# A change to a kernel

A Trainium2 kernel in raw Bass. Each change is traced through the code before it is run; then its result is given, and at the end why.

## The inputs

From the reference program:

~~~python
D_MODEL = 1024
BATCH = 1
SEQ = 512
DEPTH = 1
HEAD_DIM = 64
NSA_HEADS = 8
NSA_GROUPS = 2
NSA_REP = NSA_HEADS // NSA_GROUPS
CMP_BLOCK = 32
CMP_STRIDE = 16
CMP_HIDDEN = 256
SEL_BLOCK = 64
SEL_TOPK = 16
NSA_WINDOW = 512
NSA_QBLOCK = 128
SWA_HEADS = 8
SWA_KV_HEADS = 2
SWA_REP = SWA_HEADS // SWA_KV_HEADS
SWA_WINDOW = 128
SWA_QBLOCK = 128
D_FF = 4 * D_MODEL
NUM_BUCKETS = 32
MAX_DISTANCE = 1024
N_BIAS_HEADS = NSA_HEADS + SWA_HEADS
RMS_EPS = 1e-6
NSA_Q_DIM = NSA_HEADS * HEAD_DIM
NSA_KV_DIM = NSA_GROUPS * HEAD_DIM
SWA_Q_DIM = SWA_HEADS * HEAD_DIM
SWA_KV_DIM = SWA_KV_HEADS * HEAD_DIM
IN_SIZES = (NSA_Q_DIM,) + (NSA_KV_DIM,) * 6 + (3 * NSA_HEADS, SWA_Q_DIM, SWA_KV_DIM, SWA_KV_DIM, D_MODEL, D_MODEL)
IN_DIM = int(sum(IN_SIZES))
IN_OFFSETS = tuple(int(o) for o in np.cumsum(IN_SIZES)[:-1])
DEPTH_2 = 2
GRID_W = 64
CTX_LEN = 256
A_HEADS = D_MODEL // (2 * HEAD_DIM)
A_WIDTH = A_HEADS * 2 * HEAD_DIM
A_IN_WIDTH = 4 * A_WIDTH
B_KV_HEADS = 4
def setup_inputs(seed=0):
    out = dict(first_inputs(seed))
    for name, value in second_inputs(seed + 1).items():
        if name != "x":
            out[name + "_2"] = value
    return out
def setup_inputs(seed=0):
    import zlib
    import numpy as np
    out = dict(_drawn_inputs(seed))
    spreads = {}
    factors = {'attn_sinks': 8.0,
     'b_mod_2': 7.546,
     'norm_g_2': 7.92,
     'a_lambda_q1_2': 8.0,
     'a_lambda_k1_2': 200.0,
     'a_lambda_q2_2': 3.334,
     'a_lambda_k2_2': 2.982,
     'a_subln_g_2': 8.0,
     'b_sink_2': 8.0,
     'final_g_2': 20.784}
    for name, (base, spread) in spreads.items():
        noise = np.random.default_rng([zlib.crc32(name.encode()), seed]).standard_normal(out[name].shape)
        drawn = base * np.exp(spread * noise) if base else spread * noise
        out[name] = jnp.asarray(drawn.astype(out[name].dtype))
    for name, factor in factors.items():
        out[name] = (out[name] * factor).astype(out[name].dtype)
    return out
~~~

## The kernel

This version passes the check below. Parts that the changes do not touch are left out, as marked.

~~~python
from contextlib import ExitStack
import concourse.bass as bass
from concourse import mybir
F32 = mybir.dt.float32
F32R = mybir.dt.float32r
ALU = mybir.AluOpType
ACT = mybir.ActivationFunctionType
AX = mybir.AxisListType
P = 128
D = 1024
KT = D // P
S = 512
C = 256
SC = S + C
QT = S // P
HD = 64
REP = 4
NCMP = 31
# ... lines 19 to 22 left out
BIG = 1e30
GELU_C = 0.7978845608028654
RAW = 4
MRAW = 4
SPL = 2
BUCKETS = 32
TBL = 640
N_ATT = 25
N_G = 16
# ... lines 32 to 37 left out
U_ATT = 0
U_G = U_ATT + N_ATT
U_UP = U_G + N_G
U_OUT = U_UP + N_UP
U_MLP = U_OUT + N_OUT
U_A = U_MLP + N_MLP
U_AO = U_A + N_A
# ... lines 45 to 50 stand in the diff
    base = 16512
    KB = 1024
    with ExitStack() as ctx:
        def at(name, kb, shape, dt=F32):
            return nc.alloc_sbuf_tensor_at(name, shape, dt, offset=base + int(kb * KB))
        def sem(name):
            return ctx.enter_context(nc.semaphore(name))
        raw = at("raw", 0, [P, RAW, KT, P])
        w_h = at("w_h", 16, [P, SPL, KT, P], F32R)
        w_l = at("w_l", 24, [P, SPL, KT, P], F32R)
        x1h = at("x1h", 32, [P, KT, S], F32R)
        x1l = at("x1l", 48, [P, KT, S], F32R)
# ... lines 63 to 66 left out
        ident = at("ident", c0, [P, P])
        ones = at("ones", c0 + 0.5, [P, P])
        small = at("small", c0 + 1, [P, 896])
        rstd = at("rstd", c0 + 4.5, [P, SC])
# ... lines 71 to 78 left out
        gains = sm(56).rearrange("p (g k) -> p g k", g=7)
        bmod = sm(48)
# ... lines 81 to 83 left out
        lamv = sm(4)
        lamp = sm(2)
        lame = sm(2)
        lam = sm(1)
        subg = sm(1)
# ... lines 89 to 99 left out
        tick = sm(3)
        mulx = sm(32).rearrange("p (l v k) -> p l v k", l=2, v=2)
        assert o_[0] <= 896
        q_n = at("q_n", 64, [P, REP, S])
        q_s = at("q_s", 72, [P, REP, S])
        k_all = at("k_all", 80, [P, 3, S])
        v_all = at("v_all", 86, [P, 3, QT, P])
        gate = at("gate", 92, [P, QT, P])
        strip_s = at("strip_s", 94, [P, 8, 256])
        kcmp = at("kcmp", 102, [P, 32])
        vcmp = at("vcmp", 102.25, [P, 2, HD])
        cmask = at("cmask", 102.75, [P, QT, NCMP])
        strip_n = at("strip_n", z, [P, 8, S])
        sb1 = [at("sb1_0", z + 16, [P, REP, S]), at("sb1_1", z + 24, [P, REP, S]), at("sb1_2", z + 72, [P, REP, S])]
        vT = at("vT", z + 32, [P, 4, S])
# ... lines 115 to 117 left out
        xin = at("xin", z + 40, [P, KT, S])
        xn = at("xn", z + 56, [P, 2, SC])
        FW = 3 * 256 + 8
        fh = at("fh", z + 16, [P, 2, FW], F32R)
        fl = at("fl", z + 16 + 6.25, [P, 2, FW], F32R)
        g0 = z + 72
        hid = at("hid", g0, [P, 4, 2 * NCMP])
        gl1 = at("gl1", g0 + 1, [P, 4, 2 * NCMP])
        gl2 = at("gl2", g0 + 2, [P, 4, 2 * NCMP])
        gl3 = at("gl3", g0 + 3, [P, 4, 2 * NCMP])
        hbias = at("hbias", g0 + 4, [P, 4])
        w2 = at("w2", g0 + 4.25, [P, 2, 2, HD])
        pos = at("pos", g0 + 5.25, [P, 2, 16])
        brow = at("brow", g0 + 5.5, [16, TBL])
        onehot = at("onehot", g0 + 8, [34, TBL])
        blhs = at("blhs", g0 + 10.5, [34, 16])
# ... lines 134 to 137 left out
        g_stage = at("g_stage", z + 80, [P, 3, S])
# ... lines 139 to 172 left out
                at("b_sb2", 64, [P, REP, 640])]
        b_vT = at("b_vT", z + 64, [P, 2, SC])
        ot = at("ot", z + 80.5, [P, S])
        xo = at("xo", z, [P, KT, S])
# ... lines 177 to 189 stand in the diff
        strips_in = sem("strips_in")
        x_in = [sem("x_in0"), sem("x_in1")]
        tab_in = sem("tab_in")
        ctx_in = sem("ctx_in")
# ... lines 194 to 204 left out
        def done(ins):
            Own.n += 1
            ins.then_inc(v_self, 1)
        def settle(v):
            v.wait_ge(v_self, Own.n)
        def split_high(act, u, i=None, step=0):
            if u >= U_END and i is None:
                return
            v = lambda c: c if i is None else i * step + c
            assert step % RAW == 0
            act.wait_ge(raw_in[u % RAW], 16 * (u // RAW + 1) if i is None else i * (16 * step // RAW) + 16 * (u // RAW + 1))
            if u >= SPL:
                act.wait_ge(unit, v(u - SPL + 1))
            nc.scalar.activation(w_h[:, u % SPL], raw[:, u % RAW], ACT.Copy).then_inc(w_hi, 1)
        def load_unit(sp, u, src, i=None, step=0):
            if u >= RAW:
                sp.wait_ge(w_lo, u - RAW + 1 if i is None else i * step + (u - RAW + 1))
            sp.dma_start(raw[:, u % RAW], src).then_inc(raw_in[u % RAW], 16)
        def products(u, parts, k0=0, k1=KT, first=True, last=True):
            for k in range(k0, k1):
                for wi, w in ((0, w_h), (1, w_l)):
                    for o, xh, xl in parts:
                        mm = nc.tensor.matmul(o, w[:, u % SPL, k], xh(k), start=(first and k == k0 and wi == 0),
                                              stop=(last and k == k1 - 1 and wi == 1))
                    if wi == 0:
                        for o, xh, xl in parts:
                            mm = nc.tensor.matmul(o, w[:, u % SPL, k], xl(k), start=False, stop=False)
            return mm
        def split_ready(pe, u, i=None, step=0):
            pe.wait_ge(w_lo, u + 1 if i is None else i * step + (u + 1))
        def unit_done(eng, u, i=None, step=0):
            eng.wait_ge(unit, u + 1 if i is None else i * step + (u + 1))
        NORM_SEMS = ["src", "sq", "add", "mm", "ln", "r", "t", "hi", "lo"]
        class Norm:
            sems = {n: sem("norm_" + n) for n in NORM_SEMS}
            ends = dict.fromkeys(NORM_SEMS, 0)
            def __init__(self, **counts):
                self.base = dict(Norm.ends)
                for n in NORM_SEMS:
                    Norm.ends[n] += counts.get(n, 1 if n in ("mm", "ln", "r") else 8)
                self.src, self.sq, self.add, self.mm, self.ln, self.r, self.t, self.hi, self.lo = \
                    [Norm.sems[n] for n in NORM_SEMS]
            def wait(self, eng, name, count):
                eng.wait_ge(Norm.sems[name], self.base[name] + count)
        def square_tile(act, nm, k, src, n):
            if k >= 2:
                nm.wait(act, "add", k - 1)
            nc.scalar.activation(sq[:, k % 2, 0:n], src, ACT.Square).then_inc(nm.sq, 1)
        def add_square(v, nm, k, n):
            nm.wait(v, "sq", k + 1)
            if k == 0:
                nc.vector.tensor_copy(sqsum[:, 0:n], sq[:, 0, 0:n]).then_inc(nm.add, 1)
            else:
                nm.wait(v, "add", k)
                nc.vector.tensor_tensor(sqsum[:, 0:n], sqsum[:, 0:n], sq[:, k % 2, 0:n], ALU.add).then_inc(nm.add, 1)
        def sum_features(pe, nm, n, bank, added=KT):
            nm.wait(pe, "add", added)
            mm = nc.tensor.matmul(ps[:, bank, 0:min(n, S)], ones[:], sqsum[:, 0:min(n, S)], start=True, stop=True)
            if n > S:
                mm = nc.tensor.matmul(ps[:, bank + 1, 0:n - S], ones[:], sqsum[:, S:n], start=True, stop=True)
            mm.then_inc(nm.mm, 1)
        def make_rstd(act, nm, n, bank):
            nm.wait(act, "mm", 1)
            src = ps[:, bank:bank + 2].rearrange("p b c -> p (b c)")[:, 0:n]
            nc.scalar.activation(rstd[:, 0:n], src, ACT.Ln, bias=eps_t[:], scale=1.0 / D).then_inc(nm.ln, 1)
# ... lines 270 to 276 stand in the diff
        nm3b = Norm()
        nm4 = Norm(src=0)
        nm5 = Norm(src=0, hi=0, lo=0)
        cvec = sem("cvec")
        res_free = sem("res_free")
        f_hi = sem("f_hi")
        f_lo = sem("f_lo")
        th_a = sem("th_a")
        gel = sem("gel")
        gel_t = sem("gel_t")
        pr_mm = sem("pr_mm")
        pr_ev = sem("pr_ev")
        up_free = sem("up_free")
# ... lines 290 to 295 stand in the diff
        up_hi = sem("up_hi")
        wo_free = [sem(f"wo_free{i}") for i in range(3)]
        wo_f = [sem(f"wo_f{i}") for i in range(3)]
        ml_relu = sem("ml_relu")
# ... lines 300 to 308 left out
        ha = {n: sem("ha_" + n) for n in
              ["q", "k", "v", "g", "gt", "rope", "ro", "vt", "ve", "s", "m", "e", "a", "t", "te", "pv", "sq", "st",
               "ln", "r", "o", "hi", "lo", "w", "c", "on"]}
# ... lines 312 to 512 left out
        def steps1():
            out = []
            for g in range(2):
                gs = slice(g * HD, (g + 1) * HD)
                for i in range(QT):
                    qs = slice(i * P, (i + 1) * P)
                    n = (i + 1) * P
                    dst = (o1h[gs, 0:REP, qs], o1l[gs, 0:REP, qs])
                    gcol = lambda b, g=g, i=i: gate[:, i, g * 12 + b:g * 12 + b + 12:3]
                    q = lambda r, gs=gs, qs=qs: q_n[gs, r, qs]
                    for kind in (0, 1):
                        out.append(dict(q=q, k=[(0, k_all[gs, kind, 0:n])], kstart=[True], off=0, keys=n,
# ... lines 525 to 527 left out
                                        first=(kind == 0), last=False, dst=dst, gate=gcol(1 + kind), sink=None,
# ... lines 529 to 533 left out
            for g in range(2):
                gs = slice(g * HD, (g + 1) * HD)
                for i in range(QT):
                    qs = slice(i * P, (i + 1) * P)
                    lo = max(i - 1, 0)
                    n = (i + 1 - lo) * P
                    out.append(dict(q=lambda r, gs=gs, qs=qs: q_s[gs, r, qs],
# ... lines 541 to 544 left out
                                    first=True, last=True, dst=(o1h[gs, REP:8, qs], o1l[gs, REP:8, qs]), gate=None,
                                    sink=g * REP, clamp=False))
            return out
        def steps2():
            out = []
            for kh in range(4):
# ... lines 551 to 553 left out
                for i in range(QT):
                    qs = slice(i * P, (i + 1) * P)
                    lo, hi = max(i - 1, 0), min(i + 2, QT)
# ... lines 557 to 559 left out
                    out.append(dict(q=lambda r, gs=gs, qs=qs, kt=kt: b_q[gs, kt * REP + r, qs],
                                    k=[(C, b_k[gs, kt, S:SC]), (S, b_k[gs, kt, lo * P:hi * P])], kstart=[True, True],
                                    off=C, keys=C + n, bias=lambda r, mask=mask: mask,
                                    blocks=[(j * P, P) for j in range(2 + hi - lo)],
                                    v=[b_v[:, QT + j, kh * HD:(kh + 1) * HD] for j in range(2)]
                                    + [b_v[:, j, kh * HD:(kh + 1) * HD] for j in range(lo, hi)],
                                    first=True, last=True,
                                    dst=(x1h[gs, ts, qs], x1l[gs, ts, qs], b_g[gs, ts, qs], o_view(ot[gs, :])),
                                    gate=None, sink=8 + kh * REP, clamp=False))
            return out
        A1 = Attn("at1", steps1(), 4, 512, sb1, pt1, 3, dict(act=fin1_act, dve=fin1_dve))
        A2 = Attn("at2", steps2(), 2, 1024, b_sb, b_pt, 3, dict(act=fin2_act, dve=fin2_dve))
        A2.k2 = sem("at2_hi")
        def gate_tiles(pe, x):
            for y in (2 * x, 2 * x + 1):
                j, k = divmod(y, KT)
                u = U_G + j
# ... lines 577 to 583 stand in the diff
                    mm.then_inc(unit, 1)
        def gate_out(act, x):
            if x % 4 != 3:
# ... lines 587 to 618 stand in the diff
            for j in range(RAW):
                load_unit(sp, U_UP + j, t["w_up"][j])
            begin_after(sp, "nsa")
            for i in range(3):
                sp.wait_ge(g_out[i], 16 * len(range(i, N_G, 3)))
            sp.dma_start(tg_parts[0][:, 0:2], gates[0:2].rearrange("m p h s -> p m h s")).then_inc(gate_in[0], 16)
            sp.dma_start(tg_parts[0][:, 2:4], gates[2:4].rearrange("m p h s -> p m h s")).then_inc(gate_in[1], 16)
            for i in (1, 2):
                sp.dma_start(tg_parts[i][:], gates[2 * i + 2:2 * i + 4].rearrange("m p h s -> p m h s")).then_inc(gate_in[1], 16)
            for j in range(RAW, N_UP):
                load_unit(sp, U_UP + j, t["w_up"][j])
            sp.dma_start(hc[:, :, 0:S], t["xT"]).then_inc(x_in[0], 16)
            sp.dma_start(hc[:, :, S:SC], t["ctxT"]).then_inc(ctx_in, 16)
            with sp.Fori(0, 2) as i:
# ... lines 633 to 646 left out
            with sp.Fori(0, 2) as i:
                for j in range(4):
                    load_unit(sp, U_BO + j, t["w_bo"][bass.ds(i * 4 + j, 1)].rearrange("o p k m -> p (o k) m"), i, 4)
            for k in range(KT):
                nm5.wait(sp, "t", k + 1)
                sp.dma_start(out[:, k], xo[:, k]).then_inc(out_done, 16)
            sp.wait_ge(out_done, 16 * KT)
        @block.gpsimd
        def _(g):
            def low(u, i=None):
                g.wait_ge(w_hi, u + 1 if i is None else i * 4 + (u + 1))
                nc.gpsimd.tensor_tensor(w_l[:, u % SPL], raw[:, u % RAW], w_h[:, u % SPL].bitcast(F32),
                                        ALU.subtract).then_inc(w_lo, 1)
            head = U_END % 4
            for u in range(head):
                low(u)
# ... lines 663 to 669 stand in the diff
            pe.wait_ge(boot, 1)
            nc.tensor.matmul(ps[0:16, 6, :], blhs[:], onehot[:, 0:512], start=True, stop=True)
# ... lines 672 to 717 stand in the diff
                mm.then_inc(pr_mm, 1)
            end_phase(pe, "prep")
            begin_after(pe, "prep")
            attn_pe(pe, A1)
            for x in range(A1.blk[-1], N_G * KT // 2):
                gate_tiles(pe, x)
            end_phase(pe, "nsa")
            begin_after(pe, "nsa")
            for m in range(N_UP):
# ... lines 727 to 730 left out
                products(U_UP + m, [(ps[:, b], lambda k: o1h[:, k, :], lambda k: o1l[:, k, :])], 0, 4)
                products(U_UP + m, [(ps[:, b + 1], lambda k: o1h[:, k, :], lambda k: o1l[:, k, :])], 4, 8).then_inc(unit, 1)
# ... lines 733 to 757 left out
            with pe.Fori(0, 4) as i:
                for j in range(16):
# ... lines 760 to 762 left out
                    if j == 0:
                        for k in range(KT):
                            nm2b.wait(pe, "lo", k + 1)
                            mm = products(u, [(ps[:, 0], lambda k: x1h[:, k, :], lambda k: x1l[:, k, :])], k, k + 1,
                                          first=(k == 0), last=(k == KT - 1))
# ... lines 768 to 873 left out
            for u in range(N_B):
# ... lines 875 to 880 left out
                if u == 0:
                    for k in range(KT):
                        nm4.wait(pe, "lo", k + 1)
                        mm = products(U_B, parts, k, k + 1, first=(k == 0), last=(k == KT - 1))
                    mm.then_inc(unit, 1)
                else:
                    products(U_B + u, parts).then_inc(unit, 1)
                if u == 13:
                    for n in range(2):
                        if n:
                            pe.wait_ge(hb["ve"], 1)
                        for b in range(6):
                            mm = nc.tensor.transpose(ps[:, 4 + b // 4, (b % 4) * P:(b % 4 + 1) * P],
                                                     b_vT[:, n, b * P:(b + 1) * P], ident[:])
# ... lines 895 to 900 left out
            out_products(2, U_BO, x1h, x1l, False)
            sum_features(pe, nm5, S, 4)
        @block.scalar
        def _(act):
# ... lines 905 to 946 stand in the diff
            begin_after(act, "nsa")
            for m in range(N_UP):
                unit_done(act, U_UP + m)
                split_high(act, U_UP + m + 2)
                act.wait_ge(up_y, m + 1)
                nc.scalar.activation(y1h[:, m, :], ty[:, m % 2, :], ACT.Copy).then_inc(up_hi, 1)
            end_phase(act, "up")
            begin_after(act, "up")
            act.dma_start(crow[:].rearrange("p v k -> p (v k)"), bass.AP(t["crow"].tensor, 0, [[0, P], [1, 2 * D]])
                          ).then_inc(crow_in, 16)
            with act.Fori(0, 2) as i:
                for j in range(4):
                    unit_done(act, U_OUT + j, i, 4)
                    split_high(act, U_OUT + j + 2, i, 4)
                    nc.scalar.activation(f_t[:, bass.ds(i * 4 + j, 1), :].rearrange("p a s -> p (a s)"), ps[:, j % 2],
                                         ACT.Copy).then_inc(wo_f[0], 1)
                    nm2a.wait(act, "add", i * 4 + (j + 1))
# ... lines 964 to 970 left out
            nc.scalar.activation(ctanh[:], crow[:], ACT.Tanh, scale=0.5).then_inc(c_tanh, 1)
# ... lines 972 to 1005 left out
            def shifted(nm, l):
                for k in range(KT):
                    nm.wait(act, "t", k + 1)
                    for w, a, b in ((0, 0, S), (1, S, SC)):
                        ins = nc.scalar.activation(x2h[:, k, a:b], xn2[:, k % 2, a:b], ACT.Identity,
# ... lines 1011 to 1017 left out
            def take(head, j, ahead):
                i, c = head
                unit_done(act, U_A + 4 * c + j, i, 8)
                src = pair(0)[:, 0:SC]
# ... lines 1022 to 1094 left out
            for u in range(N_B):
# ... lines 1096 to 1100 left out
                elif u < 10:
                    nc.scalar.activation(b_k[:, u - 8, :], pair(b)[:, 0:SC], ACT.Copy).then_inc(hb["free"], 1)
                elif u < 12:
                    nc.scalar.activation(b_vT[:, u - 10, :], pair(b)[:, 0:SC], ACT.Copy).then_inc(hb["free"], 1)
                else:
                    nc.scalar.activation(b_g[:, u - 12, :], ps[:, 2 * b], ACT.Tanh, scale=0.5).then_inc(hb["gt"], 1)
# ... lines 1107 to 1113 left out
            for j in range(N_OUT):
                if j < N_OUT - 2:
                    unit_done(act, U_BO + j)
                    split_high(act, U_BO + j + 2)
# ... lines 1118 to 1121 left out
        def _(v):
            nc.vector.memset(ones[:], 1.0)
            nc.vector.memset(eps_t, EPS)
            nc.vector.memset(seps_t, SUB_EPS)
            nc.vector.memset(zero, 0.0)
# ... lines 1127 to 1145 stand in the diff
                if k >= 2:
                    nm.wait(v, "lo", k - 1)
                nc.vector.scalar_tensor_tensor(out=dst_t(k), in0=src, scalar=gain, in1=rstd[:, 0:n],
                                               op0=ALU.mult, op1=ALU.mult).then_inc(nm.t, 1)
            def lowed(nm, k, dst_t, lo_dst, hi_src):
                nm.wait(v, "hi", k + 1)
                nc.vector.tensor_tensor(lo_dst(k), dst_t(k), hi_src(k).bitcast(F32), ALU.subtract).then_inc(nm.lo, 1)
            def norm_tiles(nm, src, gain, dst_t, lo_dst, hi_src, n):
                nm.wait(v, "r", 1)
                for k in range(KT):
                    normed(nm, k, src(k), gain(k), dst_t, n)
# ... lines 1157 to 1230 stand in the diff
                    nc.vector.tensor_copy(v_all[:, n].rearrange("p t d -> p (t d)"), ps[:, 4 + n])
                else:
# ... lines 1233 to 1240 stand in the diff
                b = m % 2
                if m == 0:
                    v.wait_ge(gate_in[0], 16)
                if m == 2:
                    v.wait_ge(gate_in[1], 48)
                unit_done(v, U_UP + m)
                for h in range(2):
                    ins = nc.vector.scalar_tensor_tensor(out=tg[m][:, h, :], in0=tg[m][:, h, :], scalar=1.0,
                                                         in1=ps[:, 2 * b + h], op0=ALU.add, op1=ALU.mult)
                    ins.then_inc(up_v, 1)
                v.wait_ge(up_v, 3 * m + 2)
                nc.vector.tensor_tensor(tg[m][:, 0, :], tg[m][:, 0, :], tg[m][:, 1, :], ALU.add).then_inc(up_v, 1)
                v.wait_ge(up_v, 3 * m + 3)
                nc.vector.tensor_scalar(ty[:, b, :], tg[m][:, 0, :], 0.5, None, ALU.mult).then_inc(up_y, 1)
                v.wait_ge(up_hi, m + 1)
                nc.vector.tensor_tensor(y1l[:, m, :], ty[:, b, :], y1h[:, m, :].bitcast(F32), ALU.subtract).then_inc(up_free, 1)
            end_phase(v, "up")
            begin_after(v, "up")
            nc.vector.memset(sqsum[:, 0:S], 0.0).then_inc(nm2a.add, 2)
            nm2a.wait(v, "add", 2)
            v.drain().then_inc(wo_free[0], 2)
            with v.Fori(0, 2) as i:
                for j in range(4):
                    v.wait_ge(wo_free[0], i * 4 + (j + 3))
                    nm2a.wait(v, "add", i * 4 + (j + 2))
# ... lines 1266 to 1293 left out
            with v.Fori(0, 4) as i:
                for j in range(16):
# ... lines 1296 to 1307 left out
                    if j % 4 != 3:
# ... lines 1309 to 1311 left out
                        for w in range(2):
                            v.wait_ge(mod_mul, i * 24 + (2 * c + w + 2))
                            nc.vector.memset(tick[:, w:w + 1], 0.0)
                            nc.vector.tensor_tensor_reduce(
                                out=terms[:], in0=mraw[:, c % MRAW].rearrange("p k m -> p (k m)"), in1=crow[:, w, :],
                                scale=0.5, scalar=0.0, op0=ALU.mult, op1=ALU.add,
# ... lines 1318 to 1441 left out
                nc.vector.tensor_tensor(x2l[:, k, :], o2[:, k, :], x2h[:, k, :].bitcast(F32), ALU.subtract).then_inc(ha["lo"], 1)
# ... lines 1443 to 1492 left out
    onehot = np.zeros((34, TBL), f)
    onehot[bucket, np.arange(TBL)] = -1.0
    onehot[32] = np.where(dist >= 0, 0.0, BIG)
    onehot[33] = np.where((dist >= 0) & (dist < 128), 0.0, BIG)
    selrows = np.zeros((2, 16), f)
# ... lines 1498 to 1501 left out
    cmask = np.where(np.arange(NCMP)[None, None, :] * 16 + 31 <= tq[:, :, None], 0.0, BIG).astype(f)
# ... lines 1503 to 1512 left out
    return dict(ident=np.eye(P, dtype=f), onehot=onehot, selrows=selrows, cmask=cmask, bm0=bm0, bm1=bm1,
                cos=np.concatenate([cos, cos], 0), sin=np.concatenate([sin, sin], 0))
# ... lines 1515 to 1533 left out
    w_att = [_units(w_in[:, 512:768])[:, 0]]
# ... lines 1535 to 1554 left out
    w2 = np.stack([np.asarray(w)[0].reshape(2, P, HD) for w in (cmp_w2_k, cmp_w2_v)], 0).transpose(2, 0, 1, 3)
    pos = np.stack([np.asarray(w)[0].reshape(16, P).T for w in (cmp_pos_k, cmp_pos_v)], 1)
    gains = np.stack([np.asarray(norm_mix_pre)[0], np.asarray(norm_mix_post)[0], np.asarray(norm_mlp_pre)[0],
                      np.asarray(norm_mlp_post)[0], np.asarray(norm_g_2)[0], np.asarray(norm_g_2)[1],
                      np.asarray(final_g_2)], 0)
    ins = dict(_tables())
    ins.update(
        xT=tmajor(np.asarray(x)[0]), ctxT=tmajor(np.asarray(ctx_2)[0]), gains=cols(gains),
        bmod=cols(np.asarray(b_mod_2)).reshape(P, 48),
        crow=np.stack([np.asarray(c_2)[0], np.asarray(c_ctx_2)], 0),
        lamv=np.stack([np.asarray(a)[0] for a in (a_lambda_q1_2, a_lambda_k1_2, a_lambda_q2_2, a_lambda_k2_2)], 1),
        subg=np.asarray(a_subln_g_2)[0].reshape(P, 1), w2=w2, pos=pos, rel_bias=np.asarray(rel_bias),
        sinks=np.concatenate([np.asarray(attn_sinks)[0], np.asarray(b_sink_2)[0]]).reshape(1, 24),
        w_att=np.concatenate(w_att, 0), w_g=w_g, w_up=_units(up)[:, 0], w_out=_units(np.asarray(w_out)[0])[:, 0], w_mlp=w_mlp, w_mod=w_mod,
# ... lines 1569 to 1580 left out
~~~

## The check

Each version is built for the chip and then run in the instruction-level simulator with its race detector on. The run must end, and the outputs must be finite and agree with the reference within bounds. A version can fail by a data race, a semaphore race, a deadlock, NaN or inf, wrong values, a read of memory that it has not written, or a refusal by the build. The simulator fills memory that was never written with NaN and refuses most reads of bytes that still belong to an earlier tile. The race detector takes semaphore waits and drains, with what follows from them, as order. Queue order serves between TensorE's matmuls and transposes, except in the row-tile case below; on another engine it does not order a compute instruction's write after an earlier compute instruction's read, whatever the distance. It also counts as data races, when nothing orders them, two engines on one PSUM bank and 32-partition quadrant, reads included; two matmuls from different row tiles of one tiling mode into one bank and quadrant; and two Pool instructions in which different Q7 cores both read or both write the same 16 partitions, the cores being counted from each operand's start partition. A wait on an engine's compute instruction covers its earlier compute instructions. Most reads of SBUF or PSUM bytes last written under another tensor's name are refused, padding included.

## Change 1, to the kernel above

~~~diff
--- before.py
+++ after.py
@@ -45,6 +45,9 @@
 U_B = U_AO + N_OUT
 U_BO = U_B + N_B
 U_END = U_BO + N_OUT
+ATT_ORDER = [0, 1, 10, 11, 2, 12, 13, 3, 14, 15, 4, 16, 17, 5, 18, 19, 6, 20, 21, 7, 22, 23, 8, 24, 9]
+IS_CMP = [2 <= s < 10 for s in ATT_ORDER]
+PLAIN = [sum(not c for c in IS_CMP[:u]) for u in range(N_ATT + 1)]
 G_MIX_PRE, G_MIX_POST, G_MLP_PRE, G_MLP_POST, G_A, G_B, G_FINAL = range(7)
 SHUFFLE = [(i + 16) % 32 for i in range(32)]
 def build(nc, t, out):
@@ -177,13 +180,18 @@
         ps = ctx.enter_context(nc.psum_tensor("ps", [P, 8, 512], F32))
         def pair(n):
             return ps[:, 2 * n:2 * n + 2].rearrange("p b c -> p (b c)")
-        dbias = nc.dram_tensor("dbias", [16, P, TBL], F32, kind="Internal").ap()
+        dbias = nc.dram_tensor("dbias", [16, 8, TBL], F32, kind="Internal").ap()
         gates = nc.dram_tensor("gates", [8, P, 2, S], F32, kind="Internal").ap()
         raw_in = [sem(f"raw_in{i}") for i in range(RAW)]
         w_hi = sem("w_hi")
         w_lo = sem("w_lo")
         unit = sem("unit")
         const_in = sem("const_in")
+        gains_in = sem("gains_in")
+        late_in = sem("late_in")
+        raw_ev = sem("raw_ev")
+        cmp_ev = sem("cmp_ev")
+        gate_ev = sem("gate_ev")
         boot = sem("boot")
         brow_ok = sem("brow_ok")
         dbias_in = sem("dbias_in")
@@ -270,7 +278,7 @@
             nm.wait(act, "ln", 1)
             nc.scalar.activation(rstd[:, 0:n], rstd[:, 0:n], ACT.Exp, scale=-0.5).then_inc(nm.r, 1)
         none = dict(src=0, t=0, hi=0, lo=0)
-        nm1 = Norm(src=0)
+        nm1 = Norm(src=0, t=0)
         nm2a = Norm(**none, sq=0, add=10)
         nm2b = Norm()
         nm3a = Norm(**none)
@@ -290,6 +298,7 @@
         up_v = sem("up_v")
         f_zero = sem("f_zero")
         g_tanh = sem("g_tanh")
+        g_norm = sem("g_norm")
         g_out = [sem(f"g_out{i}") for i in range(3)]
         gate_in = [sem(f"gate_in{i}") for i in range(2)]
         up_y = sem("up_y")
@@ -577,7 +586,7 @@
                 if k == 0:
                     split_ready(pe, u)
                     if j:
-                        pe.wait_ge(g_tanh, j)
+                        pe.wait_ge(g_norm, j)
                 mm = products(u, [(ps[:, 5], lambda k: x1h[:, k, :], lambda k: x1l[:, k, :])], k, k + 1,
                               first=(k == 0), last=(k == KT - 1))
                 if k == KT - 1:
@@ -587,32 +596,49 @@
                 return
             j = x // 4
             unit_done(act, U_G + j)
-            if j >= 3:
-                act.wait_ge(g_out[j % 3], 16 * (j // 3))
-            nc.scalar.activation(g_stage[:, j % 3, :], ps[:, 5], ACT.Tanh, scale=0.5).then_inc(g_tanh, 1)
             split_high(act, U_G + j + 2)
+            act.wait_ge(g_norm, j + 1)
+            nc.scalar.activation(g_stage[:, j % 3, :], g_stage[:, j % 3, :], ACT.Tanh, scale=0.5).then_inc(g_tanh, 1)
             act.wait_ge(g_tanh, j + 1)
             act.dma_start(gates[j // 2, :, j % 2, :], g_stage[:, j % 3, :]).then_inc(g_out[j % 3], 16)
+        def gate_norm(v, j):
+            unit_done(v, U_G + j)
+            if j >= 3:
+                v.wait_ge(g_out[j % 3], 16 * (j // 3))
+            nc.vector.tensor_tensor(g_stage[:, j % 3, :], ps[:, 5], rstd[:, 0:S], ALU.mult).then_inc(g_norm, 1)
+        def gate_norms(v, n):
+            for j in range(N_G):
+                if A1.blk[n] <= 4 * j + 3 < A1.blk[n + 1]:
+                    gate_norm(v, j)
         A1.tb = 1
-        A1.between_pe, A1.between_act = gate_tiles, gate_out
+        A1.between_pe, A1.between_act, A1.between_dve = gate_tiles, gate_out, gate_norms
         mfix[A1] = sem("at1_fix")
         mfix[A2] = sem("at2_fix")
         @block.sync
         def _(sp):
-            for dst, name in ((ident[:], "ident"), (gains, "gains"), (bmod, "bmod"), (lamv[0:HD], "lamv"),
-                              (subg, "subg"), (w2[:], "w2"), (pos[:], "pos"), (onehot[:], "onehot"),
-                              (blhs[0:BUCKETS], "rel_bias"), (blhs[BUCKETS:34], "selrows"), (cmask[:], "cmask")):
+            sp.dma_start(gains, t["gains"]).then_inc(gains_in, 16)
+            load_unit(sp, 0, t["w_att"][ATT_ORDER[0]])
+            load_unit(sp, 1, t["w_att"][ATT_ORDER[1]])
+            for dst, name in ((onehot[:], "onehot"), (blhs[0:BUCKETS], "rel_bias"), (blhs[BUCKETS:34], "selrows"),
+                              (lamv[0:HD], "lamv"), (subg, "subg"), (pos[:], "pos"), (bmod, "bmod")):
                 sp.dma_start(dst, t[name]).then_inc(const_in, 16)
             sp.dma_start(sinks, bass.AP(t["sinks"].tensor, 0, [[0, P], [1, 24]])).then_inc(const_in, 16)
-            for u in range(RAW):
-                load_unit(sp, u, t["w_att"][u])
+            load_unit(sp, 2, t["w_att"][ATT_ORDER[2]])
+            load_unit(sp, 3, t["w_att"][ATT_ORDER[3]])
+            for dst, name in ((ident[:], "ident"), (w2[:], "w2"), (cmask[:], "cmask")):
+                sp.dma_start(dst, t[name]).then_inc(late_in, 16)
             sp.wait_ge(brow_ok, 2)
-            sp.dma_start(dbias, brow[:].unsqueeze(1).to_broadcast([16, P, TBL])).then_inc(dbias_in, 16)
-            sp.wait_ge(dbias_in, 16)
-            sp.dma_start(strip_n[:], bass.AP(dbias.tensor, 127, [[TBL - 1, P], [P * TBL, 8], [1, 512]])).then_inc(strips_in, 16)
-            sp.dma_start(strip_s[:], bass.AP(dbias.tensor, 8 * P * TBL + 383, [[TBL - 1, P], [P * TBL, 8], [1, 256]])).then_inc(strips_in, 16)
+            sp.dma_start(dbias, brow[:].unsqueeze(1).to_broadcast([16, 8, TBL])).then_inc(dbias_in, 16)
             for u in range(RAW, N_ATT):
-                load_unit(sp, u, t["w_att"][u])
+                load_unit(sp, u, t["w_att"][ATT_ORDER[u]])
+                if u == RAW:
+                    sp.wait_ge(dbias_in, 16)
+                if u < RAW + 16:
+                    a = 8 * (u - RAW)
+                    sp.dma_start(strip_n[a:a + 8], bass.AP(dbias.tensor, 127 - a, [[TBL - 1, 8], [8 * TBL, 8], [1, 512]])
+                                 ).then_inc(strips_in, 16)
+                    sp.dma_start(strip_s[a:a + 8], bass.AP(dbias.tensor, 8 * 8 * TBL + 383 - a,
+                                                           [[TBL - 1, 8], [8 * TBL, 8], [1, 256]])).then_inc(strips_in, 16)
             with sp.Fori(0, 4) as i:
                 for j in range(4):
                     load_unit(sp, U_G + j, t["w_g"][bass.ds(i * 4 + j, 1)].rearrange("o p k m -> p (o k) m"), i, 4)
@@ -663,7 +689,7 @@
             with g.Fori(0, (U_END - head) // 4) as i:
                 for j in range(4):
                     low(head + j, i)
-        CONSTS = 16 * 12
+        CONSTS = 16 * 8
         @block.tensor
         def _(pe):
             pe.wait_ge(const_in, CONSTS)
@@ -672,46 +698,50 @@
             nc.tensor.matmul(ps[0:16, 7, 0:128], blhs[:], onehot[:, 512:640], start=True, stop=True)
             pe.wait_ge(boot, 3)
             nc.tensor.matmul(ps[:, 5, 0:2], ones[0:HD, :], lamp[0:HD, :], start=True, stop=True).then_inc(cvec, 1)
-            sum_features(pe, nm1, S, 4)
-            plain = [(lambda k: x1h[:, k, :], lambda k: x1l[:, k, :])]
-            r = 0
             for u in range(N_ATT):
-                cmp_u = 2 <= u < 10
-                first = not (cmp_u and u % 2 == 1)
+                src = ATT_ORDER[u]
                 split_ready(pe, u)
-                if first and r >= 2:
-                    pe.wait_ge(res_free, r - 1)
-                if not cmp_u:
+                if not IS_CMP[u]:
+                    r = PLAIN[u]
+                    if r >= 3:
+                        pe.wait_ge(res_free, r - 2)
                     if u == 0:
                         for k in range(KT):
                             nm1.wait(pe, "lo", k + 1)
                             mm = products(u, [(ps[:, 0], lambda k: x1h[:, k, :], lambda k: x1l[:, k, :])], k, k + 1,
                                           first=(k == 0), last=(k == KT - 1))
                     else:
-                        mm = products(u, [(ps[:, r % 2], lambda k: x1h[:, k, :], lambda k: x1l[:, k, :])])
-                    r += 1
+                        mm = products(u, [(ps[:, r % 3], lambda k: x1h[:, k, :], lambda k: x1l[:, k, :])])
                 else:
-                    kv = (u - 2) // 4
-                    kk = u % 2
-                    pe.wait_ge(f_lo, kv + 1)
+                    kv = (src - 2) // 4
+                    c = (src - 2) // 2
+                    kk = src % 2
+                    if src == 2:
+                        pe.wait_ge(brow_ok, 2)
+                        pe.wait_ge(boot, 4)
+                    if kk == 0:
+                        pe.wait_ge(f_lo, kv + 1)
+                        if c >= 2:
+                            pe.wait_ge(cmp_ev, c - 1)
                     def fr(f, kv=kv, kk=kk):
                         return lambda k: bass.AP(f, kv * FW + kk * 8 + k, [[2 * FW, P], [256, 3], [8, 32]])
-                    mm = products(u, [(ps[:, r % 2, 0:96], fr(fh), fr(fl))], first=(kk == 0), last=(kk == 1))
-                    if kk == 1:
-                        r += 1
+                    mm = products(u, [(ps[:, 5 + c % 2, 0:96], fr(fh), fr(fl))], first=(kk == 0), last=(kk == 1))
                 mm.then_inc(unit, 1)
+                if u == 1:
+                    sum_features(pe, nm1, S, 4)
+            pe.wait_ge(late_in, 48)
             pe.wait_ge(gel, 1)
             glv = gl3[:, :, :].rearrange("p c (g n) -> p c g n", g=2)
             for g in range(2):
                 for mt in range(2):
-                    nc.tensor.matmul(ps[g * HD:(g + 1) * HD, 2, 0:NCMP], w2[:, 0, mt, :], glv[:, mt, g, :],
+                    nc.tensor.matmul(ps[g * HD:(g + 1) * HD, 3, 0:NCMP], w2[:, 0, mt, :], glv[:, mt, g, :],
                                      start=(mt == 0), stop=(mt == 1))
             for g in range(2):
                 for mt in range(2):
-                    mm = nc.tensor.matmul(ps[0:NCMP, 3, g * HD:(g + 1) * HD], glv[:, 2 + mt, g, :], w2[:, 1, mt, :],
+                    mm = nc.tensor.matmul(ps[0:NCMP, 3, P + g * HD:P + (g + 1) * HD], glv[:, 2 + mt, g, :], w2[:, 1, mt, :],
                                           start=(mt == 0), stop=(mt == 1))
             mm.then_inc(pr_mm, 1)
-            pe.wait_ge(res_free, 21)
+            pe.wait_ge(res_free, 17)
             for n in range(4):
                 for tt in range(QT):
                     mm = nc.tensor.transpose(ps[:, 4 + n, tt * P:(tt + 1) * P], vT[:, n, tt * P:(tt + 1) * P], ident[:])
@@ -905,42 +935,40 @@
             for h in range(2):
                 hs = slice(h * KT // 2, (h + 1) * KT // 2)
                 act.dma_start(xin[:, hs], t["xT"][:, hs]).then_inc(x_in[h], 16)
+            act.wait_ge(gains_in, 16)
             for k in range(KT):
                 if k % (KT // 2) == 0:
                     act.wait_ge(x_in[k // (KT // 2)], 16)
+                nc.scalar.activation(x1h[:, k, :], xin[:, k, :], ACT.Copy, scale=gains[:, G_MIX_PRE, k:k + 1]).then_inc(nm1.hi, 1)
+                if k == 3:
+                    split_high(act, 0)
+                if k == 6:
+                    split_high(act, 1)
+            for k in range(KT):
                 square_tile(act, nm1, k, xin[:, k, :], S)
-            split_high(act, 0)
-            act.wait_ge(const_in, CONSTS)
             act.wait_ge(boot, 4)
             nc.scalar.activation(lame, lame, ACT.Exp).then_inc(cvec, 1)
             make_rstd(act, nm1, S, 4)
-            for k in range(KT):
-                nm1.wait(act, "t", k + 1)
-                nc.scalar.activation(x1h[:, k, :], xn[:, k % 2, 0:S], ACT.Copy).then_inc(nm1.hi, 1)
-                if k == 2:
-                    split_high(act, 1)
-            r = 0
             for u in range(N_ATT):
                 unit_done(act, u)
                 split_high(act, u + 2)
                 if u in (0, 1):
-                    if u == 0:
-                        nm1.wait(act, "lo", KT)
+                    act.wait_ge(raw_ev, u + 1)
                     for g in range(2):
                         for op in range(2):
-                            src = ps[g * HD:(g + 1) * HD, u % 2].rearrange("p (t o) -> p t o", o=2)[:, :, op]
+                            src = vT[g * HD:(g + 1) * HD, u].rearrange("p (t o) -> p t o", o=2)[:, :, op]
                             ins = nc.scalar.activation(fh[op * HD:(op + 1) * HD, u, g * 256:(g + 1) * 256], src, ACT.Copy)
                             ins.then_inc(f_hi, 1)
                     nc.scalar.activation(fh[:, u, 512:520 + 0], pos[:, u, 0:8], ACT.Copy).then_inc(f_hi, 1)
                     nc.scalar.activation(fh[:, u, 520:528], pos[:, u, 8:16], ACT.Copy).then_inc(f_hi, 1)
-                if u == 10:
-                    act.wait_ge(gel_t, 1)
-                    nc.scalar.activation(gl2[:], gl1[:], ACT.Tanh, scale=GELU_C).then_inc(th_a, 1)
-                if u == 18:
-                    nc.scalar.activation(vT[:, 3, :], ps[:, 0], ACT.Tanh, scale=0.5).then_inc(th_a, 1)
+                if ATT_ORDER[u] == 18:
+                    act.wait_ge(gate_ev, 1)
+                    nc.scalar.activation(vT[:, 3, :], vT[:, 3, :], ACT.Tanh, scale=0.5).then_inc(th_a, 1)
+            act.wait_ge(gel_t, 1)
+            nc.scalar.activation(gl2[:], gl1[:], ACT.Tanh, scale=GELU_C).then_inc(th_a, 1)
             end_phase(act, "prep")
             begin_after(act, "prep")
-            act.wait_ge(strips_in, 32)
+            act.wait_ge(strips_in, 512)
             attn_act(act, A1)
             gate_out(act, 4 * N_G - 1)
             end_phase(act, "nsa")
@@ -1127,19 +1155,22 @@
             nc.vector.memset(fh[:].bitcast(F32), 0.0)
             nc.vector.memset(fl[:].bitcast(F32), 0.0)
             nc.vector.memset(kcmp[:], 0.0).then_inc(boot, 1)
-            for k in range(KT // 2):
-                add_square(v, nm1, k, S)
+            v.wait_ge(gains_in, 16)
+            for k in range(KT):
+                nm1.wait(v, "hi", k + 1)
+                nc.vector.scalar_tensor_tensor(out=x1l[:, k, :], in0=xin[:, k, :], scalar=gains[:, G_MIX_PRE, k:k + 1],
+                                               in1=x1h[:, k, :].bitcast(F32), op0=ALU.mult, op1=ALU.subtract).then_inc(nm1.lo, 1)
             v.wait_ge(const_in, CONSTS)
             done(nc.vector.tensor_scalar(nsinks, sinks, -1.0, None, ALU.mult))
             done(nc.vector.tensor_scalar(subs, subg, 0.5 * (1.0 - LAM_INIT), None, ALU.mult))
             lv = lamv[0:HD].rearrange("p (a b) -> p a b", b=2)
             nc.vector.tensor_tensor(lamp[0:HD], lv[:, :, 0], lv[:, :, 1], ALU.mult).then_inc(boot, 2)
-            for k in range(KT // 2, KT):
-                add_square(v, nm1, k, S)
             v.wait_ge(cvec, 1)
             nc.vector.tensor_copy(brow[:, 0:512], ps[0:16, 6, :]).then_inc(brow_ok, 1)
             nc.vector.tensor_copy(brow[:, 512:640], ps[0:16, 7, 0:128]).then_inc(brow_ok, 1)
             nc.vector.tensor_copy(lame, ps[:, 5, 0:2]).then_inc(boot, 1)
+            for k in range(KT):
+                add_square(v, nm1, k, S)
             v.wait_ge(cvec, 2)
             done(nc.vector.tensor_scalar(lam, lame[:, 0:1], lame[:, 1:2], LAM_INIT, ALU.subtract, ALU.add))
             def normed(nm, k, src, gain, dst_t, n):
@@ -1157,74 +1188,71 @@
                     if k:
                         lowed(nm, k - 1, dst_t, lo_dst, hi_src)
                 lowed(nm, KT - 1, dst_t, lo_dst, hi_src)
-            norm_tiles(nm1, lambda k: xin[:, k, :], lambda k: gains[:, G_MIX_PRE, k:k + 1], lambda k: xn[:, k % 2, 0:S],
-                       lambda k: x1l[:, k, :], lambda k: x1h[:, k, :], S)
-            r = 0
+            nm1.wait(v, "r", 1)
+            rs1 = rstd[:, 0:S]
             for u in range(N_ATT):
-                if 2 <= u < 10:
-                    if u % 2 == 1:
+                src_u = ATT_ORDER[u]
+                if IS_CMP[u]:
+                    if src_u % 2 == 1:
                         unit_done(v, u)
-                        c = (u - 2) // 2
-                        done(nc.vector.tensor_copy(hbias[:, c:c + 1], ps[:, r % 2, 64:65]))
+                        c = (src_u - 2) // 2
+                        done(nc.vector.tensor_copy(hbias[:, c:c + 1], ps[:, 5 + c % 2, 64:65]))
                         settle(v)
-                        src = ps[:, r % 2, 0:64].rearrange("p (g n) -> p g n", g=2)[:, :, 0:NCMP]
+                        src = ps[:, 5 + c % 2, 0:64].rearrange("p (g n) -> p g n", g=2)[:, :, 0:NCMP]
                         nc.vector.tensor_scalar(hid[:, c, :].rearrange("p (g n) -> p g n", g=2), src, hbias[:, c:c + 1], None,
-                                                ALU.add).then_inc(res_free, 1)
-                        r += 1
-                    if u == 9:
-                        v.wait_ge(res_free, 6)
+                                                ALU.add).then_inc(cmp_ev, 1)
+                    if src_u == 9:
+                        v.wait_ge(cmp_ev, 4)
                         done(nc.vector.tensor_tensor(gl1[:], hid[:], hid[:], ALU.mult))
                         settle(v)
                         done(nc.vector.tensor_scalar(gl1[:], gl1[:], 0.044715, 1.0, ALU.mult, ALU.add))
                         settle(v)
                         nc.vector.tensor_tensor(gl1[:], gl1[:], hid[:], ALU.mult).then_inc(gel_t, 1)
                     continue
+                b = PLAIN[u] % 3
+                unit_done(v, u)
                 if u in (0, 1):
+                    nc.vector.tensor_tensor(vT[:, u, :], ps[:, b], rs1, ALU.mult).then_inc(raw_ev, 1)
+                    v.wait_ge(raw_ev, u + 1)
+                    nc.vector.memset(tick[:, 0:1], 0.0).then_inc(res_free, 1)
                     for g in range(2):
                         for op in range(2):
                             v.wait_ge(f_hi, 6 * u + 4)
-                            src = ps[g * HD:(g + 1) * HD, u % 2].rearrange("p (t o) -> p t o", o=2)[:, :, op]
+                            src = vT[g * HD:(g + 1) * HD, u].rearrange("p (t o) -> p t o", o=2)[:, :, op]
                             dsl = (slice(op * HD, (op + 1) * HD), u, slice(g * 256, (g + 1) * 256))
-                            ins = nc.vector.tensor_tensor(fl[dsl], src, fh[dsl].bitcast(F32), ALU.subtract)
-                    ins.then_inc(res_free, 1)
+                            done(nc.vector.tensor_tensor(fl[dsl], src, fh[dsl].bitcast(F32), ALU.subtract))
                     v.wait_ge(f_hi, 6 * u + 6)
                     for a, b in ((0, 8), (8, 16)):
-                        ins = nc.vector.tensor_tensor(fl[:, u, 512 + a:512 + b], pos[:, u, a:b],
-                                                      fh[:, u, 512 + a:512 + b].bitcast(F32), ALU.subtract)
-                    ins.then_inc(f_lo, 1)
-                elif u < 14:
-                    unit_done(v, u)
-                    nc.vector.tensor_scalar(q_n[:, u - 10, :], ps[:, r % 2], -0.125, None, ALU.mult).then_inc(res_free, 1)
-                elif u < 16:
-                    unit_done(v, u)
-                    nc.vector.tensor_copy(k_all[:, u - 14, :], ps[:, r % 2]).then_inc(res_free, 1)
-                elif u < 18:
-                    unit_done(v, u)
-                    nc.vector.tensor_copy(vT[:, u - 16, :], ps[:, r % 2]).then_inc(res_free, 1)
-                elif u == 18:
-                    v.wait_ge(th_a, 2)
-                    done(nc.vector.tensor_scalar(hbias[:, 0:1], lam, 1.0, None, ALU.mult))
+                        done(nc.vector.tensor_tensor(fl[:, u, 512 + a:512 + b], pos[:, u, a:b],
+                                                     fh[:, u, 512 + a:512 + b].bitcast(F32), ALU.subtract))
                     settle(v)
-                    nc.vector.tensor_copy(hbias[:, 1:2], hbias[:, 0:1]).then_inc(res_free, 1)
-                elif u < 23:
-                    unit_done(v, u)
-                    nc.vector.tensor_scalar(q_s[:, u - 19, :], ps[:, r % 2], -0.125, None, ALU.mult).then_inc(res_free, 1)
-                elif u == 23:
-                    unit_done(v, u)
-                    nc.vector.tensor_copy(k_all[:, 2, :], ps[:, r % 2]).then_inc(res_free, 1)
+                    nc.vector.memset(tick[:, 1:2], 0.0).then_inc(f_lo, 1)
+                elif src_u < 14:
+                    nc.vector.scalar_tensor_tensor(out=q_n[:, src_u - 10, :], in0=ps[:, b], scalar=-0.125, in1=rs1,
+                                                   op0=ALU.mult, op1=ALU.mult).then_inc(res_free, 1)
+                elif src_u < 16:
+                    nc.vector.tensor_tensor(k_all[:, src_u - 14, :], ps[:, b], rs1, ALU.mult).then_inc(res_free, 1)
+                elif src_u < 18:
+                    nc.vector.tensor_tensor(vT[:, src_u - 16, :], ps[:, b], rs1, ALU.mult).then_inc(res_free, 1)
+                elif src_u == 18:
+                    nc.vector.tensor_tensor(vT[:, 3, :], ps[:, b], rs1, ALU.mult).then_inc(gate_ev, 1)
+                    v.wait_ge(gate_ev, 1)
+                    nc.vector.memset(tick[:, 0:1], 0.0).then_inc(res_free, 1)
+                elif src_u < 23:
+                    nc.vector.scalar_tensor_tensor(out=q_s[:, src_u - 19, :], in0=ps[:, b], scalar=-0.125, in1=rs1,
+                                                   op0=ALU.mult, op1=ALU.mult).then_inc(res_free, 1)
+                elif src_u == 23:
+                    nc.vector.tensor_tensor(k_all[:, 2, :], ps[:, b], rs1, ALU.mult).then_inc(res_free, 1)
                 else:
-                    unit_done(v, u)
-                    nc.vector.tensor_copy(vT[:, 2, :], ps[:, r % 2]).then_inc(res_free, 1)
-                r += 1
-                if u == 10:
-                    v.wait_ge(th_a, 1)
-                    done(nc.vector.scalar_tensor_tensor(out=gl3[:], in0=gl2[:], scalar=1.0, in1=hid[:], op0=ALU.add,
-                                                        op1=ALU.mult))
-                    settle(v)
-                    nc.vector.tensor_scalar(gl3[:], gl3[:], 0.5, None, ALU.mult).then_inc(gel, 1)
+                    nc.vector.tensor_tensor(vT[:, 2, :], ps[:, b], rs1, ALU.mult).then_inc(res_free, 1)
+            v.wait_ge(th_a, 2)
+            done(nc.vector.scalar_tensor_tensor(out=gl3[:], in0=gl2[:], scalar=1.0, in1=hid[:], op0=ALU.add,
+                                                op1=ALU.mult))
+            settle(v)
+            nc.vector.tensor_scalar(gl3[:], gl3[:], 0.5, None, ALU.mult).then_inc(gel, 1)
             v.wait_ge(pr_mm, 1)
-            nc.vector.tensor_copy(kcmp[:, 0:NCMP], ps[:, 2, 0:NCMP])
-            nc.vector.tensor_copy(vcmp[0:NCMP].rearrange("p g d -> p (g d)"), ps[0:NCMP, 3, 0:P])
+            nc.vector.tensor_copy(kcmp[:, 0:NCMP], ps[:, 3, 0:NCMP])
+            nc.vector.tensor_copy(vcmp[0:NCMP].rearrange("p g d -> p (g d)"), ps[0:NCMP, 3, P:2 * P])
             for n in range(4):
                 v.wait_ge(pr_mm, n + 2)
                 if n < 3:
@@ -1233,8 +1261,10 @@
                     nc.vector.tensor_scalar(gate[:].rearrange("p t d -> p (t d)"), ps[:, 4 + n], 0.5, 0.5, ALU.mult, ALU.add)
             end_phase(v, "prep")
             begin_after(v, "prep")
-            v.wait_ge(strips_in, 32)
+            v.wait_ge(strips_in, 512)
             attn_dve(v, A1)
+            for j in range(A1.blk[-1] // 4, N_G):
+                gate_norm(v, j)
             end_phase(v, "nsa")
             begin_after(v, "nsa")
             for m in range(N_UP):
~~~

### Trace

1. Inventory, in diff order.
 - ATT_ORDER, IS_CMP and PLAIN are new.
 - dbias shrinks to [16, 8, TBL]. New semaphores are gains_in, late_in, raw_ev, cmp_ev, gate_ev and g_norm. nm1 drops its t count.
 - gate_tiles waits on g_norm. The gate product goes ps bank 5 -> DVE -> g_stage -> ScalarE in place. A between_dve hook is added.
 - The sync queue reorders its loads, splits const_in and late_in, and cuts the strips into 32 DMAs. CONSTS becomes 128.
 - PE: plain units use banks 0-2, compression banks 5/6, and the small compression products bank 3. sum_features follows unit 1.
 - ScalarE: x1h is Copy of xin times gain, squares come later, and fh is built from vT.
 - DVE: x1l comes from xin, rstd is applied at evacuation, fl is built from vT, and the gelu moves to the end.

2. Constants. The first list has 7 names, plus sinks, giving 8 DMAs = 128 = CONSTS. late_in gets 3 * 16 = 48, and PE waits for 48 before w2 and ident. DVE reads cmask after pr_mm, which follows that wait. gains_in is waited for on ScalarE and on DVE. This closes.

3. Strips. `if u < RAW + 16` covers u = 4..19, which is 16 trips of 2 DMAs: 512, the awaited value. For a = 0, partition i, head h, the address is 127 + 639i + 5120h + j, so row i, column 127 - i + j. For a = 120 it starts at 7 + 639i, column 7 - i, down to 0. The largest column is 127 + 511 = 638 < 640. strip_s starts at 8*8*640, head 8, largest column 383 + 255 = 638. `sp.wait_ge(dbias_in, 16)` precedes the first read. Values and bounds agree.

4. Plain banks. ATT_ORDER has 25 entries with 8 compression ones, so 17 are plain. Trip u = 0: r = 0, bank 0. u = 2: source 10, r = 2, bank 2. u = 3: r = 3, bank 0, waits res_free >= 1, the release of r = 0. The last plain, u = 23, has r = 16, bank 1, waits 14, the release of r = 13, which also used bank 1. Each plain branch adds one to res_free, so 17 is reachable. For sources 0, 1 and 18 the release is a tick memset after a wait on the reading instruction. The banks are guarded.

5. Compression banks. Sources 2,3 / 4,5 / 6,7 / 8,9 use banks 5, 6, 5, 6. The interleaved plain units stay in banks 0-2, so their start flags leave banks 5/6 alone. Source 2 waits brow_ok 2 and boot 4, after the boot reads of banks 6 and 5. c = 2 waits cmp_ev 1 and c = 3 waits cmp_ev 2. Accumulation survives.

6. Could the start-up deadlock? ScalarE issues splits 0 and 1 inside the x1h loop. PE runs units 0 and 1, then sum_features waits nm1.add 8. DVE reaches add_square after cvec 1, which PE raised before unit 0. ScalarE squares wait only for those adds, and make_rstd waits nm1.mm, raised after unit 1. The lame Exp waits boot 4, supplied by DVE before its adds. No cycle appears.

7. Are the raw rows in vT overwritten too early? Source 16 writes vT[:, 0] at u = 11. ScalarE's reads are covered by f_hi, and the DVE reads are marked with `done(...)` and then settled before the f_lo tick. Tick rewrites are likewise separated by the settles. No race here.

8. Are the operands of the new fl subtraction legal? The new source is `src = vT[g * HD:(g + 1) * HD, u]...`, while the second input is `fh[dsl].bitcast(F32)` with dsl starting at partition `op * HD`. Both vT and fh come from `at(...)`, so both are SBUF.
 - g = 0, op = 0: starts 0 and 0.
 - g = 0, op = 1: vT starts at partition 0, fh at partition 64.
 - g = 1, op = 0: vT at 64, fh at 0.
 - g = 1, op = 1: 64 and 64.
 In the removed line src was `ps[g * HD:(g + 1) * HD, u % 2]`, a PSUM operand, so only one SBUF input existed. Now two of the four tensor_tensor instructions per unit have two SBUF inputs with different start partitions. The Trainium skill (VectorE: DVE Perf Modes) states that the compiler back end compares the start partitions of the SBUF inputs of `tensor_tensor` and refuses the instruction with NCC_IBIR297 when they differ. No printed line makes the starts equal. The ScalarE copy with the same shift has one tensor input and is outside that rule.

9. Other new two-input DVE operands. x1l takes xin and x1h, both from partition 0. The evacuations take ps and rs1, one PSUM and one SBUF. The pos/fh subtraction starts both at 0. Only the fl lines offend.

10. Gelu and transposes. th_a reaches 1 at source 18 and 2 at gl2. DVE waits 2, then raises gel, and PE waits gel before reading vT[:, 3]. Banks 4-7 have been read by then. Bank 3 holds kcmp in columns 0:31 and vcmp in 128:256, with each group finished before the next start. Consistent.

11. Gates. PE waits g_norm j before refilling bank 5. DVE waits for the earlier g_out before rewriting a g_stage slot, and ScalarE waits g_norm j + 1 before the in-place tanh. The call of between_dve is in left-out lines, so its placement is not judged.

12. Weighing. The schedule, semaphore counts and values in the printed lines hold together. The fl subtraction is a static operand fault, independent of any schedule, and would be met at the build before simulation. The forecast is a refusal by the build over the SBUF inputs at partitions 0 and 64.

Verdict before the run: the build refuses it (chance of passing: 8 in 100).

### Result

The version passed the check. It also gave the right result on a Trainium2 chip.

## Why change 1 passed

A near version deadlocked:

~~~text
DeadlockException: Deadlock detected!
simulate(): machine quiescent with 7 timeline(s) still parked — deadlock:
  The program has branches, so an instruction said to be still to come may never run.
  Core 0: ACT is stuck at I-7491 (Activation, kernel.py:601): g_norm (Sem146) is 15 and must be >= 16. Everything found on this core that adds to it has run; DVE I-10154 (TensorTensor, kernel.py:608) is the last in program order.
[cut]
~~~

From that version to this one:

~~~diff
--- before.py
+++ after.py
@@ -279,5 +279,5 @@
             nc.scalar.activation(rstd[:, 0:n], rstd[:, 0:n], ACT.Exp, scale=-0.5).then_inc(nm.r, 1)
         none = dict(src=0, t=0, hi=0, lo=0)
-        nm1 = Norm(src=0)
+        nm1 = Norm(src=0, t=0)
         nm2a = Norm(**none, sq=0, add=10)
         nm2b = Norm()
@@ -1264,4 +1264,6 @@
             v.wait_ge(strips_in, 512)
             attn_dve(v, A1)
+            for j in range(A1.blk[-1] // 4, N_G):
+                gate_norm(v, j)
             end_phase(v, "nsa")
             begin_after(v, "nsa")
~~~

The easiest place to break is the gate hand-off. ScalarE now waits `act.wait_ge(g_norm, j + 1)`, so DVE must issue all `N_G` = 16 norms. `gate_norms` covers only j with 4j + 3 below the last `A1.blk` entry. PE runs the rest after attention, from `A1.blk[-1]` to 63, and `gate_out(act, 4 * N_G - 1)` needs j = 15.

The tail `for j in range(A1.blk[-1] // 4, N_G)` is the exact complement, since 4j + 3 < B means j < B // 4. The near version lacks it. Its message shows `g_norm` at 15, needing 16, with ScalarE at the Tanh and DVE's TensorTensor already run. So one norm belongs to the tail and `A1.blk[-1] // 4` is 15.

`Norm(src=0, t=0)` guards a second count. `nm1` no longer runs `normed`, which raised `t`. Default counts would add 8 to the base of later norms, and their `t` waits would likely hang too (not run alone).

The deciding rule comes from the code: the increments issued must reach each awaited count. The message confirms it for `g_norm`.

The trace in hindsight. Step 8 went wrong. It read the starts correctly (`vT` at `g * HD`, `fh` at `op * HD`) but took the skill page's NCC_IBIR297 refusal as certain for this build. The build accepted the kernel and the chip gave the right result, so page and result disagree on that refusal.

The same page's hang model was not applied. The g = 0, op = 1 subtraction is followed by one whose first input moves from quadrant 0 to 2, hence held. The g = 1, op = 0 one is followed by one whose output moves from quadrant 0 to 2, also held. By that model neither hangs. Step 9's "Only the fl lines offend" and step 12's forecast fall with it.

Step 11 checked waits but never counted `g_norm` to 16 or visited the tail loop. Step 1 listed the dropped `t` without testing it against the removed `norm_tiles(nm1, ...)`. Visiting the tail loop and testing the dropped `t` were possible from printed lines. The bank and strip counts in steps 3 to 5 recount correctly.

To carry over. When a producer step moves to another engine inside interleaved attention blocks, count its increments through the leftover units after the last block, and remove the counts of any increments that the change drops. For DVE inputs in different quadrants, apply the skill's held and hang model rather than treating the stated compiler refusal as settled.
